# A change to a kernel

A Trainium2 kernel in Tile. Each change is traced through the code before it is run; then its result is given, and at the end why.

## The inputs

From the reference program:

~~~python
D_MODEL = 1024
BATCH = 1
SEQ = 512
DEPTH = 2
CHUNK = 128
A_HEADS = 4
A_HEAD_DIM = D_MODEL // 8
A_WIDTH = A_HEADS * A_HEAD_DIM
POOL_WINDOWS = (2, 4, 8, 16)
POOL_GROUPS = len(POOL_WINDOWS)
POOL_DIM = D_MODEL // 8
B_WIDTH = POOL_GROUPS * POOL_DIM
MIX_WIDTH = A_WIDTH + B_WIDTH
IN_WIDTH = 2 * A_WIDTH + B_WIDTH
CONV_DIM = D_MODEL
CONV_WIDTH = 31
FFN_DIM = ((8 * D_MODEL // 3 + 127) // 128) * 128
FFN_CONV_WIDTH = 3
DEEPNORM_ALPHA = (2 * DEPTH) ** 0.25
DEEPNORM_BETA = (8 * DEPTH) ** -0.25
ADA_INIT = 0.5
LN_EPS = 1e-5
N_EVEN = (DEPTH + 1) // 2
N_ODD = DEPTH // 2
kernel_name = "hybrid_sgu_pool_conformer_deepnorm_adaln"
_first_inputs = setup_inputs
_narrow_inputs = setup_inputs
~~~

The reference program's inputs, by name, type and shape:

~~~text
x: float32 [1, 512, 1024]
c: float32 [1, 1024]
mix_ada_w: float32 [2, 1024, 3072]
mix_ada_b: float32 [2, 3072]
mix_ln_g: float32 [2, 1024]
mix_ln_b: float32 [2, 1024]
ab_w_in: float32 [1, 1024, 1536]
ab_sgu_ln_g: float32 [1, 512]
ab_sgu_ln_b: float32 [1, 512]
ab_ws: float32 [1, 4, 128, 128]
ab_bs: float32 [1, 4, 128]
ab_pool_w: float32 [1, 4, 128, 128]
ab_pool_scale: float32 [1, 512]
ab_w_out: float32 [1, 1024, 1024]
cv_w_in: float32 [1, 1024, 2048]
cv_dw: float32 [1, 31, 1024]
cv_dw_b: float32 [1, 1024]
cv_ln_g: float32 [1, 1024]
cv_ln_b: float32 [1, 1024]
cv_w_out: float32 [1, 1024, 1024]
ffn_ada_w: float32 [2, 1024, 3072]
ffn_ada_b: float32 [2, 3072]
ffn_w_up: float32 [2, 1024, 5632]
ffn_dw: float32 [2, 3, 5632]
ffn_dw_b: float32 [2, 5632]
ffn_w_down: float32 [2, 2816, 1024]
ffn_ln_g: float32 [2, 1024]
ffn_ln_b: float32 [2, 1024]
~~~

## The kernel

This version passes the check below.

~~~python
from contextlib import ExitStack
import concourse.bass as bass
import concourse.tile as tile
from concourse import mybir
from concourse.masks import make_identity
F32 = mybir.dt.float32
F32R = mybir.dt.float32r
AF = mybir.ActivationFunctionType
ALU = mybir.AluOpType
P = 128
D = 1024
S = 512
KD = D // P
ST = S // P
FF = 2816
NF = FF // P
SPLIT = 12
ALPHA = 4.0 ** 0.25
EPS = 1e-5
TAPS = 31
HALO = TAPS // 2
WINDOWS = (2, 4, 8, 16)
PADW = 8
CONV = (
    ((0, 12),), ((0, 31),), ((0, 0),), ((0, 0),), ((0, 17),), ((0, 17), (0, 20),), ((31, 0), (22, 0),), ((26, 0), (0, 12),),
)
CONV_END = (0, 2, 1, 3, 6, 4, 5, 7)
V_TAPS, G_TAPS, D_TAPS = 14, 9, 10
V_STEP, G_STEP, T_STEP = 4, 4, 1
PRODS = 4
G_FILL, V_FILL, T_FILL = 4, 3, 22
V_AHEAD, V_BETWEEN = 4, 2
G_LATE = 2
X_FIRST, X_THEN = 5, 3
BACK = 5
LAST = 4
WAKE = 6, 24
ORDER = mybir.DependencyInfo(mybir.DependencyClass.NoSync, mybir.DependencyReason.DATA)
_COLS = {}
def _col_layout():
    at = 0
    for name, n in (
        ("ada_b", 4 * 24), ("ln_g", 3 * 8), ("ln_b", 3 * 8), ("ffn_dw", 2 * 3 * 44), ("ffn_dw_b", 2 * 44),
        ("pool_scale", 4), ("cv_dw", TAPS * 8), ("cv_dw_b", 8), ("cv_ln_g", 8), ("cv_ln_b", 8),
        ("sgu_g", 4), ("sgu_b", 4),
    ):
        _COLS[name] = (at, n)
        at += n
    return at
NCOL = _col_layout()
TW = S + 2 * PADW * 2
TAIL = 6
class _Flag:
    on = False
class _Engine:
    def __init__(self, engine, pin, flag):
        self.engine, self.pin, self.flag = engine, pin, flag
    def __getattr__(self, name):
        def call(*args, **kw):
            ins = getattr(self.engine, name)(*args, **kw)
            return self.pin(ins) if self.flag.on else ins
        return call
def body(ctx, tc, a):
    nc = tc.nc
    const = ctx.enter_context(tc.tile_pool(name="const", bufs=1))
    wp = ctx.enter_context(tc.tile_pool(name="wp", bufs=1))
    hp = ctx.enter_context(tc.tile_pool(name="hp", bufs=1))
    xp = ctx.enter_context(tc.tile_pool(name="xp", bufs=1, side="right"))
    tp = ctx.enter_context(tc.tile_pool(name="tmp", bufs=9, side="right"))
    sm = ctx.enter_context(tc.tile_pool(name="small", bufs=4, side="right"))
    pp = ctx.enter_context(tc.tile_pool(name="ps", bufs=8, space=bass.MemoryType.PSUM))
    def psum():
        return pp.tile([P, 512], F32, name="ps")
    def tmp(n=512, dtype=F32):
        return tp.tile([P, TW], dtype, name="t")[:, 0:n]
    in_order = _Flag()
    pin = tc.keep_in_program_order
    pool_order = _Flag()
    T, V, A, Q = (_Engine(e, pin, in_order) for e in (nc.tensor, nc.vector, nc.scalar, nc.sync))
    G = _Engine(nc.gpsimd, pin, pool_order)
    def behind(ins, other):
        if other is not None:
            tc.add_manual_dep(ins.ins, other.ins.name, ORDER, reason="issue order")
        return ins
    def fetch(dst, src):
        pin(Q.dma_start(dst, src))
    mhalf = const.tile([P, 1], F32, name="mhalf")
    G.memset(mhalf, -0.5)
    warm = const.tile([P, 1], F32, name="warm")
    A.activation(warm, mhalf, AF.Silu)
    cb = const.tile([P, D], F32, name="cb")
    crow = [tmp()[0:1] for _ in range(2)]
    for d in range(2):
        fetch(crow[d], a["c"][:, d * 512 : (d + 1) * 512])
    cols = const.tile([P, NCOL], F32, name="cols")
    ident = const.tile([P, P], F32, name="ident")
    make_identity(nc, ident)
    ones = const.tile([P, P], F32, name="ones")
    G.memset(ones, 1.0)
    def col(name, i, n=1):
        at, _ = _COLS[name]
        return cols[:, at + i : at + i + n]
    def load(src):
        w = xp.tile([P, 1024], F32, name="w", bufs=4)
        Q.dma_start(w, src)
        return w
    def split(src, after=None):
        return parts(load(src), after)
    def parts(w, after=None, eng=None, low_after=None, at=slice(0, 1024)):
        hi = wp.tile([P, 1024], F32R, name="whi", bufs=7)[:, at]
        lo = wp.tile([P, 1024], F32R, name="wlo", bufs=7)[:, at]
        w = w[:, at]
        if eng is None:
            behind(A.copy(hi, w), after)
        else:
            eng.tensor_copy(hi, w)
        behind(V.tensor_tensor(lo, w, hi.bitcast(F32), ALU.subtract), low_after)
        return hi, lo
    def ready(w, after=None):
        return w if isinstance(w, tuple) else split(w, after)
    dp = ctx.enter_context(tc.tile_pool(name="dram", bufs=1, space=bass.MemoryType.DRAM))
    kept = {}
    def keep(key, pair, n=1024):
        kept[key] = [dp.tile([P, 1024], F32, name=f"{part}_{'_'.join(map(str, key))}") for part in ("keephi", "keeplo")]
        for d, v in zip(kept[key], pair):
            Q.dma_start(d[:, 0:n], v[:, 0:n].bitcast(F32))
    def recall(key, n=1024):
        pair = tuple(wp.tile([P, 1024], F32R, name=name, bufs=7) for name in ("whi", "wlo"))
        for v, d in zip(pair, kept[key]):
            Q.dma_start(v[:, 0:n].bitcast(F32), d[:, 0:n])
        return pair
    def mm3(ps, lhs, rhs, start, stop, in_order=False):
        (lh, ll), (rh, rl) = lhs, rhs
        first = T.matmul(ps, lh, rh, start=start, stop=False)
        if in_order is True:
            pin(first)
        elif in_order:
            behind(first, in_order)
        T.matmul(ps, lh, rl, start=False, stop=False)
        T.matmul(ps, ll, rh, start=False, stop=stop)
    mods = [const.tile([P, 24], F32, name=f"mod{i}") for i in range(4)]
    def ada_dot(i, j, w, after=None):
        behind(V.tensor_tensor_reduce(w, w, cb, 1.0, 0.0, ALU.mult, ALU.add, mods[i][:, j : j + 1]), after)
    def ada_tile(i, j, after=None):
        ada_dot(i, j, load(a["ada"][i, j]), after)
    def ada_bias(i, j, n=1):
        V.tensor_tensor(mods[i][:, j : j + n], mods[i][:, j : j + n], col("ada_b", 24 * i + j, n), ALU.add)
    def gate_column(i):
        g = sm.tile([P, 8], F32, name="gcol")
        V.tensor_scalar(g, mods[i][:, 16:24], 1.0, 1.0 / ALPHA, ALU.add, ALU.mult)
        return g
    def gate_bcast(g):
        out = xp.tile([P, D], F32, name="gate", bufs=1)
        for h in range(2):
            ps = psum()
            for k in range(4):
                one = g[:, 4 * h + k : 4 * h + k + 1]
                T.transpose(ps[:, k * P : (k + 1) * P], one.broadcast_to([P, P]), ident)
            A.copy(out[:, h * 512 : (h + 1) * 512], ps)
        return out
    def affine(i, ln):
        ga = sm.tile([P, 8], F32, name="ga")
        be = sm.tile([P, 8], F32, name="be")
        V.tensor_scalar_add(ga, mods[i][:, 8:16], 1.0)
        V.tensor_tensor(be, ga, col("ln_b", 8 * ln, 8), ALU.mult)
        V.tensor_tensor(be, be, mods[i][:, 0:8], ALU.add)
        V.tensor_tensor(ga, ga, col("ln_g", 8 * ln, 8), ALU.mult)
        return ga, be
    x = [xp.tile([P, D], F32, name=f"x{s}") for s in range(ST)]
    def rstd_of(mv, eps):
        rs = sm.tile([P, 1], F32, name="rs")
        V.tensor_scalar_add(rs, mv[:, 1:2], eps)
        G.tensor_tensor(rs, rs, mhalf, ALU.pow)
        return rs
    def accumulate(s, d, ps, gate, eng):
        cs = slice(d * 512, (d + 1) * 512)
        t = tmp()
        V.tensor_tensor(t, ps, gate[:, cs], ALU.mult)
        eng.tensor_tensor(x[s][:, cs], x[s][:, cs], t, ALU.add)
    def ln_rows(ln, d, new=tmp):
        out = []
        for n in ("lng_rows", "lnb_rows"):
            t = new()
            tc.keep_in_program_order(A.dma_start(t, a[n][ln : ln + 1, d * 512 : (d + 1) * 512].partition_broadcast(P)))
            out.append(t)
        return out
    def new_h():
        return (hp.tile([P, KD, S], F32R, name="hhi", bufs=1), hp.tile([P, KD, S], F32R, name="hlo", bufs=1))
    def stats_half(s, d, st, after=None):
        op = V.bn_stats(st[:, 6 * d : 6 * d + 6], x[s][:, d * 512 : (d + 1) * 512])
        behind(op, after)
    def stats(s, st):
        mv = sm.tile([P, 2], F32, name="mv")
        pin(V.bn_aggr(mv, st))
        rs = sm.tile([P, 1], F32, name="rs")
        pin(V.tensor_scalar_add(rs, mv[:, 1:2], EPS / ALPHA**2))
        G.tensor_tensor(rs, rs, mhalf, ALU.pow)
        return mv, rs
    def to_psum(s):
        pss = []
        for g in range(2):
            ps = psum()
            for k in range(4):
                pin(T.transpose(ps[:, k * P : (k + 1) * P], x[s][:, (4 * g + k) * P : (4 * g + k + 1) * P], ident))
            pss.append(ps)
        return pss
    def modulate(s, pss, AB, h):
        ga, be = AB
        ss = slice(s * P, (s + 1) * P)
        ts = []
        for g in range(2):
            t = tmp()
            for k in range(4):
                kk = 4 * g + k
                o, i_ = t[:, k * P : (k + 1) * P], pss[g][:, k * P : (k + 1) * P]
                pin(A.activation(o, i_, AF.Identity, bias=be[:, kk : kk + 1], scale=ga[:, kk : kk + 1]))
            t = t.rearrange("p (k c) -> p k c", k=4)
            last = pin(A.copy(h[0][:, 4 * g : 4 * g + 4, ss], t))
            ts.append(t)
        return ts, last
    def low(s, ts, h):
        ss = slice(s * P, (s + 1) * P)
        for g in range(2):
            hi, lo = (v[:, 4 * g : 4 * g + 4, ss] for v in h)
            last = pin(V.tensor_tensor(lo, ts[g], hi.bitcast(F32), ALU.subtract))
        return last
    def finish_x(s, d, gb, eng=V, after=None):
        xd = x[s][:, d * 512 : (d + 1) * 512]
        behind(eng.tensor_tensor(xd, xd, gb[0], ALU.mult), after)
        eng.tensor_tensor(xd, xd, gb[1], ALU.add)
    def act_hi(ap_, t):
        hi = ap_.tile([P, S], F32R, name="ahi")
        A.copy(hi, t)
        return ap_, t, hi
    def act_lo(part):
        ap_, t, hi = part
        lo = ap_.tile([P, S], F32R, name="alo")
        V.tensor_tensor(lo, t, hi.bitcast(F32), ALU.subtract)
        return hi, lo
    def split_act(ap_, t):
        return act_lo(act_hi(ap_, t))
    def sl(pair, *idx):
        return tuple(v[idx] for v in pair)
    def out_one(ps, acts, w, k, s, nk, in_order=False, c0=0):
        n = ps.shape[-1]
        at = (k % 2) * 512 + c0
        act = acts[k]
        if isinstance(act, list):
            act, s = act[s // 2], s % 2
        mm3(ps, sl(act, slice(None), slice(s * P, (s + 1) * P)), sl(w, slice(None), slice(at, at + n)), k == 0, k == nk - 1, in_order)
    def out_half(acts, wsrc, d, gate, before=None, side=None):
        pss = [psum() for _ in range(ST)]
        nk = 2 * len(wsrc)
        for kp in range(nk // 2):
            w = ready(wsrc[kp])
            if side:
                side()
            for k in (2 * kp, 2 * kp + 1):
                if before:
                    before(k)
                for s in range(ST):
                    out_one(pss[s], acts, w, k, s, nk, before is not None)
        for s in range(ST):
            accumulate(s, d, pss[s], gate, G)
    def out_last(acts, wsrc, tail, ahead, cut=False, begun=0):
        sts = [sm.tile([P, 12], F32, name="st") for _ in range(begun, ST - cut)]
        for s in range(begun, ST - cut):
            stats_half(s, 0, sts[s - begun])
        if cut:
            sts.append(sm.tile([P, 24], F32, name="stc"))
            for c in range(2):
                V.bn_stats(sts[-1][:, 6 * c : 6 * c + 6], x[ST - 1][:, c * 256 : (c + 1) * 256])
        pss = [psum() for _ in range(begun, ST)]
        nk = len(acts)
        head = 0 if begun else nk - tail
        for kp in range(head // 2):
            w = ready(wsrc[kp])
            for k in (2 * kp, 2 * kp + 1):
                for s in range(ST):
                    out_one(pss[s], acts, w, k, s, nk)
        ws = {kp: ready(wsrc[kp]) for kp in range(head // 2, nk // 2)}
        ahead()
        for s in range(ST):
            if s < begun:
                yield s, None, None
                continue
            ps = pss[s - begun]
            if cut and s == ST - 1:
                ps = ps[:, 0:256], psum()[:, 0:256]
                for c in range(2):
                    for k in range(nk):
                        out_one(ps[c], acts, ws[k // 2], k, s, nk, k == 0, c * 256)
            else:
                for k in range(head, nk):
                    out_one(ps, acts, ws[k // 2], k, s, nk, k == head)
            yield s, ps, sts[s - begun]
    def take(s, ps, st, gate):
        parts = ps if isinstance(ps, tuple) else (ps,)
        n = 512 // len(parts)
        for i, ps in enumerate(parts):
            t = tmp(n)
            cs = slice(512 + i * n, 512 + (i + 1) * n)
            at = 6 * (len(parts) + i)
            pin(V.tensor_tensor(t, ps, gate[:, cs], ALU.mult))
            pin(V.tensor_tensor(x[s][:, cs], x[s][:, cs], t, ALU.add))
            pin(V.bn_stats(st[:, at : at + 6], x[s][:, cs]))
        return stats(s, st)
    def centre(s, mv, rs):
        for d in range(2):
            xd = x[s][:, d * 512 : (d + 1) * 512]
            pin(V.tensor_scalar(xd, xd, mv[:, 0:1], rs, ALU.subtract, ALU.mult))
    def to_next(acts, wsrc, gate, AB, srcs, begun=0):
        h = new_h()
        ws = []
        prev = None
        def ahead():
            ws.extend(ready(s_) for s_ in srcs[: 3 if begun else 4])
        for s, ps, st in out_last(acts, wsrc, TAIL, ahead, begun=begun):
            if prev is not None:
                pss = to_psum(prev)
            if ps is not None:
                mean = take(s, ps, st, gate)
            if prev is not None:
                ts, _ = modulate(prev, pss, AB, h)
            if ps is not None:
                centre(s, *mean)
            if prev is not None:
                low(prev, ts, h)
            prev = s
        n = len(srcs)
        ws.extend(ready(s_) for s_ in srcs[len(ws) :])
        pss = [psum() for _ in range(n)]
        for c0, c1 in ((0, 256), (256, 512)):
            for f in range(n):
                w = tuple(v.rearrange("p (k m) -> p k m", k=KD) for v in ws[f])
                for k in range(KD):
                    mm3(pss[f][:, c0:c1], sl(w, slice(None), k), sl(h, slice(None), k, slice(c0, c1)), k == 0, k == KD - 1)
                if c0 == 0 and f == 1:
                    pt = to_psum(prev)
                    ts, last = modulate(prev, pt, AB, h)
                    last = last, low(prev, ts, h)
        return h, pss, last
    def proj_tiles(h, srcs, after=None):
        out = []
        for s_ in srcs:
            w = tuple(v.rearrange("p (k m) -> p k m", k=KD) for v in ready(s_, after))
            ps = psum()
            for k in range(KD):
                mm3(ps, sl(w, slice(None), k), sl(h, slice(None), k), k == 0, k == KD - 1)
            out.append(ps)
        return out
    def conv3(l, f, ps):
        at = l * 132
        acc = tmp()
        A.activation(acc, ps, AF.Identity, bias=col("ffn_dw_b", l * 44 + f), scale=col("ffn_dw", at + 44 + f))
        V.scalar_tensor_tensor(acc[:, 1:S], ps[:, 0 : S - 1], col("ffn_dw", at + f), acc[:, 1:S], ALU.mult, ALU.add)
        V.scalar_tensor_tensor(acc[:, 0 : S - 1], ps[:, 1:S], col("ffn_dw", at + 88 + f), acc[:, 0 : S - 1], ALU.mult, ALU.add)
        return acc
    def ffn(ap_, l, h, ps4, last, mod_i, side, side_out=None):
        def pair(i, pg, pv):
            g = conv3(l, i, pg)
            v = conv3(l, NF + i, pv)
            gl = tmp()
            A.activation(gl, g, AF.Gelu_apprx_tanh)
            V.tensor_tensor(gl, gl, v, ALU.mult)
            return split_act(ap_, gl)
        w = a["ffn_up"]
        acts = []
        for i in range(NF):
            pg, pv = ps4[2 * i : 2 * i + 2] if i < 2 else proj_tiles(h, [w[l, 2 * i], w[l, 2 * i + 1]], last[0] if i < 5 else None)
            acts.append(pair(i, pg, pv))
            side(i)
            if i == 10:
                gate = gate_bcast(gate_column(mod_i))
            if i == SPLIT - 1:
                for d in range(2):
                    out_half(acts, [a["ffn_downA"][l, d, kp] for kp in range(SPLIT // 2)], d, gate, side=side_out)
                acts = []
        out_half(acts, [a["ffn_downB"][l, 0, kp] for kp in range((NF - SPLIT) // 2)], 0, gate, side=side_out)
        return acts, gate
    h = new_h()
    in_order.on = pool_order.on = True
    with tc.tile_pool(name="l0", bufs=1) as l0, tc.tile_pool(name="l0a", bufs=8) as ap_:
        vn = l0.tile([P, ST, 512], F32, name="vn")
        extra = l0.tile([P, D], F32, name="extra")
        bsb = l0.tile([P, 4, P], F32, name="bsb")
        wsT = l0.tile([P, 4, P], F32, name="wsT")
        pw = l0.tile([P, 4, P], F32, name="pw")
        w_in, wz, w_out = a["ab_in"], a["ab_inz"], a["ab_out"]
        band = l0.tile([P, 4, P + 4 * PADW], F32, name="band")
        sc1 = sm.tile([P, 8], F32, name="sc1")
        def project(k, w, xT):
            sck = sm.tile([P, 1], F32, name="sck")
            V.tensor_tensor(sck, mods[0][:, 8 + k : 9 + k], sc1[:, k : k + 1], ALU.add)
            ada_bias(0, k)
            if k:
                w = parts(w)
            A.activation(xT, xT, AF.Identity, bias=mods[0][:, k : k + 1], scale=sck)
            A.copy(h[0][:, k], xT)
            if not k:
                w = parts(w, eng=V)
            V.tensor_tensor(h[1][:, k], xT, h[0][:, k].bitcast(F32), ALU.subtract)
            hk = sl(h, slice(None), k)
            ops = [(vps[s], sl(hk, slice(None), slice(s * P, (s + 1) * P)), sl(w, slice(None), slice(512, 1024))) for s in range(ST)]
            ops += [(ups[f], sl(w, slice(None), slice(f * P, (f + 1) * P)), hk) for f in range(4)]
            if k:
                for ps, l_, r_ in ops:
                    mm3(ps, l_, r_, False, k == KD - 1)
                return
            for ps, l_, r_ in ops:
                T.matmul(ps, l_[0], r_[0], start=True, stop=False)
            for part in range(2):
                for n, (ps, l_, r_) in enumerate(ops):
                    h_low = part if n >= ST else 1 - part
                    T.matmul(ps, l_[h_low], r_[1 - h_low], start=False, stop=False)
        fetch(cols[:, 0:96], a["cols"][:, 0:96])
        V.tensor_scalar_add(sc1, col("ada_b", 8, 8), 1.0)
        wake = psum()
        for _ in range(WAKE[0]):
            T.transpose(wake[:, 0:P], ident, ident)
        for d in range(2):
            A.activation(crow[d], crow[d], AF.Silu)
        for d in range(2):
            ps = psum()
            T.matmul(ps, ones[0:1], crow[d], start=True, stop=True)
            (V.tensor_copy if d else A.copy)(cb[:, d * 512 : (d + 1) * 512], ps)
        for _ in range(WAKE[1]):
            T.transpose(wake[:, 0:P], ident, ident)
        vps = [psum() for _ in range(ST)]
        ups = [psum() for _ in range(4)]
        for k in range(KD):
            if k:
                w = load(w_in[k])
            for j in (8 + k, k):
                stage = x[(2 * k + (j < 8)) % 4]
                fetch(stage, a["ada"][0, j])
                ada_dot(0, j, stage)
            xT = tmp()
            fetch(xT, a["xT"][k])
            if k == 0:
                w = load(w_in[k])
            project(k, w, xT)
        A.activation(warm, mhalf, AF.Gelu_apprx_tanh)
        wzs = [split(wz[0])]
        fetch(wsT, a["wsT"])
        wzs.append(split(wz[1]))
        fetch(cols[:, 96:], a["cols"][:, 96:])
        fetch(bsb, a["bs"].partition_broadcast(P))
        def gate_load(*js):
            for j in js:
                fetch(x[j % 4], a["ada"][0, j])
        def gate_dot(*js):
            for j in js:
                ada_dot(0, j, x[j % 4])
        stages = [vn[:, 0:2].rearrange("p a b -> p (a b)"), vn[:, 2:4].rearrange("p a b -> p (a b)"), extra]
        def place(j):
            return stages[j % 7]
        def mod_load(*js):
            for j in js:
                fetch(place(j), a["ada"][1, j])
        def mod_dot(*js):
            for j in js:
                ada_dot(1, j, place(j))
        for s in range(ST):
            A.activation(vn[:, s], vps[s], AF.Gelu_apprx_tanh)
        us = []
        for f in range(4):
            u = tmp()
            A.activation(u, ups[f], AF.Gelu_apprx_tanh)
            us.append(u)
        py = psum()
        for hd in range(4):
            T.matmul(py[:, hd * P : (hd + 1) * P], ones, wsT[:, hd], start=True, stop=True)
        zps = [psum() for _ in range(ST)]
        def z_one(kp, k, s):
            mm3(zps[s], sl(h, slice(None), k, slice(s * P, (s + 1) * P)),
                sl(wzs[kp], slice(None), slice((k % 2) * 512, (k % 2 + 1) * 512)), k == 0, k == KD - 1)
        def z_proj(kp):
            for k in (2 * kp, 2 * kp + 1):
                for s in range(ST):
                    z_one(kp, k, s)
        wzs.append(load(wz[2]))
        gate_load(16, 17)
        wzs.append(load(wz[3]))
        gate_load(18, 19)
        wo = [load(w_out[0, 0])]
        mod_load(2)
        wo.append(load(w_out[0, 1]))
        z_proj(0)
        z_proj(1)
        mvs = []
        for s in range(ST):
            st = sm.tile([P, 6], F32, name="stv")
            mv = sm.tile([P, 2], F32, name="mv")
            V.bn_stats(st, vn[:, s])
            V.bn_aggr(mv, st)
            mvs.append((mv, rstd_of(mv, EPS)))
        wzs[2] = parts(wzs[2])
        for s, (mv, rs) in enumerate(mvs):
            nm = sm.tile([P, 1], F32, name="nm")
            V.scalar_tensor_tensor(nm, mv[:, 0:1], -1.0, rs, ALU.mult, ALU.mult)
            A.activation(vn[:, s], vn[:, s], AF.Identity, bias=nm, scale=rs)
        for hd in range(4):
            V.scalar_tensor_tensor(bsb[:, hd], py[:, hd * P : (hd + 1) * P], col("sgu_b", hd), bsb[:, hd], ALU.mult, ALU.add)
        gate_dot(16, 17)
        gate_load(20, 21)
        wzs[3] = parts(wzs[3])
        mixed = []
        for hd in range(4):
            ps = psum()
            for n_ in range(ST):
                T.matmul(ps[:, n_ * P : (n_ + 1) * P], vn[:, n_, hd * P : (hd + 1) * P], wsT[:, hd], start=True, stop=True)
            mixed.append(ps)
        acts = [None] * 8
        def sgu_gate(hd):
            ps, t = mixed[hd], us[hd]
            n_ = ps.rearrange("p (n q) -> p n q", n=ST)
            V.scalar_tensor_tensor(n_, n_, col("sgu_g", hd), bsb[:, hd : hd + 1, :].broadcast_to([P, ST, P]), ALU.mult, ALU.add)
            V.tensor_tensor(t, ps, t, ALU.mult)
            return act_hi(ap_, t)
        gate_dot(18, 19)
        gate_load(22, 23)
        fetch(band, a["band"])
        fetch(pw, a["pool_w"])
        wo[0] = parts(wo[0])
        mod_dot(2)
        mod_load(0, 1)
        gate_dot(20, 21)
        wo.append(load(w_out[0, 2]))
        mod_load(2 + 7)
        z_proj(2)
        p = [sgu_gate(0), sgu_gate(1)]
        wo[1] = parts(wo[1])
        wo.append(load(w_out[0, 3]))
        fetch(x[0], a["x"][0])
        acts[0], acts[1] = (act_lo(q) for q in p)
        p = [sgu_gate(2), sgu_gate(3)]
        gate_dot(22, 23)
        fetch(x[1], a["x"][1])
        ada_bias(0, 16, 8)
        g0 = gate_column(0)
        mod_dot(0, 1)
        acts[2], acts[3] = (act_lo(q) for q in p)
        zr = []
        for s in range(ST):
            for k in (6, 7):
                z_one(3, k, s)
            z = tmp()
            A.copy(z, zps[s])
            zr.append(z)
        def pool_mean(g):
            ps = psum()
            gs = slice(g * P, (g + 1) * P)
            wide = P + 2 * PADW
            for s in range(ST):
                b0 = s * P - PADW
                c0, c1 = max(b0, 0), min((s + 1) * P + PADW, S)
                for c, e in ((c0, c0 + 2 * PADW), (c0 + 2 * PADW, c1)) if s else ((c0, c1),):
                    T.matmul(ps[:, c:e], zr[s][:, gs], band[:, g, c - b0 : e - b0], start=s == 0, stop=False)
            for side, s, at in ((0, 0, 0), (1, ST - 1, S - PADW)):
                m = wide + side * PADW
                T.matmul(ps[:, at : at + PADW], zr[s][:, gs], band[:, g, m : m + PADW], start=False, stop=side == 1)
            t = tmp()
            A.copy(t, ps)
            return t
        def pool_mix(g, z):
            ps = psum()
            T.matmul(ps, pw[:, g], z, start=True, stop=True)
            t = tmp()
            A.mul(t, ps, col("pool_scale", g))
            return act_hi(ap_, t)
        stage = hp.tile([P, 4, D], F32, name="hlo", bufs=1)
        stages.extend(stage[:, i] for i in range(4))
        pss = [psum() for _ in range(ST)]
        def out0(*ks):
            for k in ks:
                for s in range(ST):
                    out_one(pss[s], order, wo[k // 2], k, s, 8)
        order = acts[0:4]
        out0(0, 1)
        mod_load(3, 4)
        mod_load(5, 6)
        mod_load(7, 8)
        wo[2] = parts(wo[2])
        mod_dot(9)
        wo[3] = parts(wo[3])
        m3, m2 = pool_mean(3), pool_mean(2)
        fetch(x[2], a["x"][2])
        wl = [load(w_out[1, 0])]
        mod_dot(3, 4)
        mod_load(10, 11)
        mod_dot(5)
        out0(2)
        p3, p2 = pool_mix(3, m3), pool_mix(2, m2)
        out0(3)
        mod_dot(6)
        wl.append(load(w_out[1, 1]))
        mod_load(12, 13)
        mod_dot(7)
        acts[7], acts[6] = act_lo(p3), act_lo(p2)
        wl[0] = parts(wl[0])
        wl.append(load(w_out[1, 2]))
        mod_dot(8)
        mod_load(14, 15)
        m1, m0 = pool_mean(1), pool_mean(0)
        mod_dot(10, 11)
        fetch(x[3], a["x"][3])
        wl[1] = parts(wl[1])
        wl.append(load(w_out[1, 3]))
        order = [acts[i] for i in (0, 1, 2, 3, 7, 6)]
        out0(4)
        mod_dot(12, 13)
        p1, p0 = pool_mix(1, m1), pool_mix(0, m0)
        out0(5)
        acts[5], acts[4] = act_lo(p1), act_lo(p0)
        wl[2] = parts(wl[2])
        up = [load(a["ffn_up"][0, j]) for j in range(2)]
        mod_dot(14, 15)
        wl[3] = parts(wl[3])
        up[0] = parts(up[0])
        order = [acts[i] for i in (0, 1, 2, 3, 7, 6, 5, 4)]
        out0(6, 7)
        up[1] = parts(up[1])
        ada_bias(1, 0, 16)
        ga_be = affine(1, 0)
        gate = gate_bcast(g0)
        for s in range(ST):
            accumulate(s, 0, pss[s], gate, G)
        in_order.on = pool_order.on = False
        h, ps4, last = to_next(order, wl, gate, ga_be, [*up, a["ffn_up"][0, 2], a["ffn_up"][0, 3]])
    todo = [(1, j) for j in range(16, 24)] + [(2, j) for j in range(24)] + [(3, j) for j in range(24)]
    gb = {}
    def deferred(ln, i):
        if i in (2, 5):
            gb[0] = ln_rows(ln, i // 3)
        if i in (3, 4, 6, 7):
            for s in ((0, 1) if i in (3, 6) else (2, 3)):
                finish_x(s, (i - 3) // 3, gb[0])
    first = last[1]
    todo_d = [(i, g) for i, tile_ in enumerate(CONV) for g in range((max(pe for pe, _ in tile_) + 7) // 8)]
    todo_w = [("cv_in", j) for j in range(4, 16)] + [("cv_out", d, kp) for kp in range(4) for d in range(2)]
    taps = col("cv_dw", 0, TAPS * KD)
    def diagonal(i, g):
        n = min(max(pe for pe, _ in CONV[i]) - 8 * g, 8)
        pair = tuple(wp.tile([P, 1024], F32R, name=name, bufs=7) for name in ("whi", "wlo"))
        for j in range(n):
            at = i * TAPS + 8 * g + j
            for v, t in zip(pair, (taps_hi, taps_lo)):
                G.tensor_scalar(v[:, j * P : (j + 1) * P], ident, t[:, at : at + 1].bitcast(F32), 0.0, ALU.mult, ALU.add)
        keep(("diag", i, g), pair, n * P)
    def ahead0():
        if todo_w:
            key = todo_w.pop(0)
            src = a[key[0]]
            for n in key[1:]:
                src = src[n]
            keep(key, split(src))
    def side0(i):
        deferred(0, i)
        if i == 2:
            A.copy(taps_hi, taps)
            V.tensor_tensor(taps_lo, taps, taps_hi.bitcast(F32), ALU.subtract)
        if i >= 9 and todo_d:
            diagonal(*todo_d.pop(0))
        if i in (13, 15, 17):
            ahead0()
        for _ in range(3 if i >= 2 else 0):
            if todo:
                m, j = todo.pop(0)
                ada_tile(m, j, first)
                if j == 23:
                    ada_bias(m, *((16, 8) if m == 1 else (0, 24)))
    with tc.tile_pool(name="taps", bufs=1, side="right") as tp_, tc.tile_pool(name="f0", bufs=12) as ap_:
        taps_hi = tp_.tile([P, TAPS * KD], F32R, name="taphi")
        taps_lo = tp_.tile([P, TAPS * KD], F32R, name="taplo")
        acts, gate = ffn(ap_, 0, h, ps4, last, 1, side0, ahead0)
        h, ps4, last = to_next(acts, [a["ffn_downB"][0, 1, kp] for kp in range((NF - SPLIT) // 2)], gate, affine(2, 1), [a["cv_in"][j] for j in range(4)])
        gbs = []
        for n in ("lng_rows", "lnb_rows"):
            w = xp.tile([P, 1024], F32, name="w", bufs=4)
            Q.dma_start(w, a[n][1:2, :].partition_broadcast(P))
            gbs.append(w)
    with tc.tile_pool(name="l1", bufs=1) as l1, tc.tile_pool(name="l1a", bufs=25) as ap_:
        def buf(n=S, dtype=F32):
            return ap_.tile([P, TW], dtype, name="a")[:, 0:n]
        cvs = [buf() for _ in range(KD)]
        now, later = ([[], [], []] for _ in range(2))
        second = buf()
        prods, nth = [buf() for _ in range(PRODS)], [0]
        todo_d, joins = [], ([], [])
        last_v, held, held_g = [None], [], []
        pool_order.on = True
        def tap(i, j):
            return col("cv_dw", i * TAPS + j)
        def conv_v(i, z, dst, js, cs, alone):
            sums = [acc[:, cs] for acc in accs[: 2 if len(js) > 5 else 1]]
            for n, j in enumerate(js):
                zj = z[:, j + cs.start : j + cs.stop]
                ps = sums[n % len(sums)]
                if n == 0 and alone:
                    op = V.tensor_scalar(ps, zj, tap(i, j), col("cv_dw_b", i), ALU.mult, ALU.add)
                elif n < len(sums):
                    op = V.tensor_scalar_mul(ps, zj, tap(i, j))
                else:
                    op = V.scalar_tensor_tensor(dst[:, cs] if n == len(js) - 1 else ps, zj, tap(i, j), ps, ALU.mult, ALU.add)
                if cs.start:
                    behind(op, held.pop(0) if held else last_v[0])
                last_v[0] = op
                yield
            if len(sums) > 1:
                last_v[0] = V.tensor_tensor(dst[:, cs], sums[len(js) % 2], dst[:, cs], ALU.add)
        def conv_g(i, z, js, cs):
            sums = [cvs[i][:, cs], second[:, cs]][: 2 if len(js) > 3 else 1]
            for n, j in enumerate(js):
                zj = z[:, j + cs.start : j + cs.stop]
                o = sums[n % len(sums)]
                if n == 0:
                    A.activation(o, zj, AF.Identity, bias=col("cv_dw_b", i), scale=tap(i, j))
                elif n < len(sums):
                    A.mul(o, zj, tap(i, j))
                else:
                    t = prods[nth[0] % len(prods)][:, cs]
                    nth[0] += 1
                    behind(A.mul(t, zj, tap(i, j)), held_g.pop(0) if held_g else None)
                    G.tensor_tensor(o, o, t, ALU.add)
                yield
            if len(sums) > 1:
                G.tensor_tensor(sums[0], sums[0], sums[1], ALU.add)
        def diagonals(i, out, n):
            for j in range(n):
                if j % 8 == 0:
                    group = recall(("diag", i, j // 8), min(n - j, 8) * P)
                out.append(sl(group, slice(None), slice(j % 8 * P, j % 8 * P + P)))
                yield
        def conv_t(i, zh, zl, diag, cs, n):
            ps = psum()[:, cs]
            for j in range(n):
                while len(diag) <= j:
                    advance(todo_d, 1)
                at = slice(j + cs.start, j + cs.stop)
                mm3(ps, diag[j], (zh[:, at], zl[:, at]), j == 0, j == n - 1, cs.start > 0)
                yield
            A.activation(cvs[i][:, cs], ps, AF.Identity, bias=col("cv_dw_b", i))
        def advance(jobs, n):
            while n and jobs:
                if next(jobs[0][1], jobs) is jobs:
                    jobs.pop(0)
                else:
                    n -= 1
        def glu(i, pa, pg):
            sig = tmp()
            sigmoid = A.activation(sig, pg, AF.Sigmoid)
            if i == KD - 1:
                behind(A.activation(warm, mhalf, AF.Silu), sigmoid)
            z = buf(S + 2 * HALO)
            G.memset(z[:, 0:HALO], 0.0)
            G.memset(z[:, HALO + S :], 0.0)
            product = V.tensor_tensor(z[:, HALO : HALO + S], pa, sig, ALU.mult)
            most = max(pe for pe, _ in CONV[i])
            if most:
                zh, zl = buf(S + 2 * HALO, F32R), buf(S + 2 * HALO, F32R)
                A.copy(zh, z)
                V.tensor_tensor(zl, z, zh.bitcast(F32), ALU.subtract)
                diag = []
                todo_d.append((i, diagonals(i, diag, most)))
            width = S // len(CONV[i])
            own = None
            for when, (pe, mine) in enumerate(CONV[i]):
                cs = slice(when * width, (when + 1) * width)
                jobs = (now, later)[when]
                if pe:
                    jobs[2].append((i, conv_t(i, zh, zl, diag, cs, pe)))
                if mine:
                    jobs[1].append((i, conv_g(i, z, range(mine), cs)))
                first = max(pe, mine)
                if first < TAPS:
                    if own is None:
                        own = buf() if any(map(sum, CONV[i])) else cvs[i]
                    jobs[0].append((i, conv_v(i, z, own if first else cvs[i], range(first, TAPS), cs, not first)))
                    if first:
                        joins[when].append((i, own, cs))
            return product
        def join(when, tiles):
            for i, acc, cs in [j for j in joins[when] if j[0] in tiles]:
                V.tensor_tensor(cvs[i][:, cs], acc[:, cs], cvs[i][:, cs], ALU.add)
            joins[when][:] = [j for j in joins[when] if j[0] not in tiles]
        rest = [(s, d) for s in range(ST) for d in range(2)]
        def finish(n, after):
            for s, d in rest[:n]:
                cs = slice(d * 512, (d + 1) * 512)
                finish_x(s, d, [w[:, cs] for w in gbs], V, after)
            del rest[:n]
        accs = [psum() for _ in range(2)]
        finish(X_FIRST, last[1])
        nxt = [recall(("cv_in", j)) for j in (4, 5)]
        for i in range(KD):
            if i < 2:
                pa, pg = ps4[2 * i], ps4[2 * i + 1]
            else:
                pa, pg = proj_tiles(h, nxt)
                if i == 4:
                    gate = gate_bcast(gate_column(2))
                if i + 1 < KD:
                    nxt = [recall(("cv_in", j)) for j in (2 * i + 2, 2 * i + 3)]
                advance(now[0], V_TAPS)
            product = glu(i, pa, pg)
            if i:
                advance(now[1], G_TAPS)
            else:
                finish(X_THEN, product)
            advance(todo_d, D_TAPS)
        st = sm.tile([P, ST, 24], F32, name="st4", bufs=1)
        mv = sm.tile([P, ST, 2], F32, name="mv4", bufs=1)
        rs = sm.tile([P, ST], F32, name="rs4", bufs=1)
        nm = sm.tile([P, ST], F32, name="nm4", bufs=1)
        rows = {}
        def by_rows(hf, n, chunks):
            per = KD // chunks
            for c in n:
                for s in (2 * hf, 2 * hf + 1):
                    g, k0 = c * per // 4, c * per % 4
                    if (g, s) not in rows:
                        rows[g, s] = psum()
                    for k in range(k0, k0 + per):
                        t = T.transpose(rows[g, s][:, k * P : (k + 1) * P], cvs[CONV_END[4 * g + k]][:, s * P : (s + 1) * P], ident)
                        if hf:
                            pin(t)
                    V.bn_stats(st[:, s, 6 * c : 6 * c + 6], rows[g, s][:, k0 * P : (k0 + per) * P])
        def normalise(hf):
            ss = (2 * hf, 2 * hf + 1)
            two = slice(2 * hf, 2 * hf + 2)
            for s in ss:
                V.bn_aggr(mv[:, s], st[:, s, 0 : 12 if hf else 24])
            V.tensor_scalar_add(rs[:, two], mv[:, two, 1], EPS)
            G.tensor_tensor(rs[:, two], rs[:, two], mhalf.broadcast_to([P, 2]), ALU.pow)
            V.scalar_tensor_tensor(nm[:, two], mv[:, two, 0], -1.0, rs[:, two], ALU.mult, ALU.mult)
            for s in ss:
                n0, n1 = tmp(), tmp()
                last = V.tensor_scalar(n0, rows[0, s], mv[:, s, 0:1], rs[:, s : s + 1], ALU.subtract, ALU.mult)
                A.activation(n1, rows[1, s], AF.Identity, bias=nm[:, s : s + 1], scale=rs[:, s : s + 1])
                rows[0, s], rows[1, s] = n0, n1
            return last
        acts = [[None, None] for _ in range(KD)]
        pairs, highs, lows = {}, [], []
        def back(n, hf):
            if n >= KD:
                return
            k = CONV_END[n]
            ps = psum()[:, 0:256]
            for e in range(2):
                pin(T.transpose(ps[:, e * P : (e + 1) * P], rows[n // 4, 2 * hf + e][:, (n % 4) * P : (n % 4 + 1) * P], ident))
            t = tmp(256)
            soft = pin(A.activation(t, ps, AF.Silu, bias=col("cv_ln_b", k), scale=col("cv_ln_g", k)))
            if n % 2 == 0:
                pairs[hf] = buf(S, F32R), buf(S, F32R)
            hi, lo = sl(pairs[hf], slice(None), slice((n % 2) * 256, (n % 2 + 1) * 256))
            highs.append(pin(A.copy(hi, t)))
            lows.append(V.tensor_tensor(lo, t, hi.bitcast(F32), ALU.subtract))
            acts[n][hf] = hi, lo
            if n == KD - 1 and hf:
                behind(A.activation(warm, mhalf, AF.Gelu_apprx_tanh), soft)
        while any(now):
            advance(now[0], V_STEP)
            advance(now[1], G_STEP)
            for _ in range(T_STEP):
                advance(todo_d, 1)
                advance(now[2], 1)
            if not rows and not any(i in CONV_END[:4] for jobs in now for i, _ in jobs):
                join(0, CONV_END[:4])
                by_rows(0, (0, 1), 4)
        advance(later[1], G_FILL)
        join(0, CONV_END)
        first_half = last_v[0]
        by_rows(0, (2, 3), 4)
        advance(later[0], V_FILL)
        normal = normalise(0)
        advance(later[2], T_FILL)
        for n in range(BACK):
            back(n, 0)
        while later[2]:
            advance(later[2], 1)
        wo = [[("cv_out", d, kp) for kp in range(4)] for d in range(2)]
        acc0 = [psum() for _ in range(2)]
        def out(acc, d, hf, k, es=(0, 1)):
            if len(wo[d][k // 2]) == 3:
                wo[d][k // 2] = recall(wo[d][k // 2])
            for e in es:
                out_one(acc[e], acts, wo[d][k // 2], k, 2 * hf + e, KD, True)
        for k in range(KD):
            back(k + BACK, 0)
            out(acc0, 0, 0, k)
        held += [normal] * V_AHEAD + [op for op in lows for _ in range(V_BETWEEN)]
        held_g += highs[:G_LATE] + [op for op in highs[G_LATE:] for _ in range(V_BETWEEN)]
        while any(later):
            advance(later[0], 2)
            advance(later[1], 1)
        for s in range(2):
            accumulate(s, 0, acc0[s], gate, G)
        join(1, CONV_END)
        acc1 = [psum() for _ in range(2)]
        by_rows(1, (0,), 2)
        for k in range(2):
            out(acc1, 1, 0, k)
        by_rows(1, (1,), 2)
        normalise(1)
        for k in range(2, 6):
            out(acc1, 1, 0, k)
        acc0 = [psum() for _ in range(2)]
        for n in range(BACK):
            back(n, 1)
        for k in range(KD):
            back(k + BACK, 1)
            out(acc0, 0, 1, k)
            if k == LAST:
                for s in range(2):
                    for kk in (6, 7):
                        out(acc1, 1, 0, kk, (s,))
                    st_ = sm.tile([P, 12], F32, name="st")
                    stats_half(s, 0, st_, lows[KD + LAST])
                    centre(s, *take(s, acc1[s], st_, gate))
        for s in range(2, ST):
            accumulate(s, 0, acc0[s - 2], gate, G)
        h, ps4, last = to_next(acts, wo[1], gate, affine(3, 2), [a["ffn_up"][1, j] for j in range(4)], 2)
    pool_order.on = False
    def side1(i):
        deferred(2, i)
        if i == NF - 1:
            gb[0] = ln_rows(3, 0), ln_rows(3, 1)
    with tc.tile_pool(name="f1", bufs=12) as ap_:
        acts, gate = ffn(ap_, 1, h, ps4, last, 3, side1)
        for s, ps, st in out_last(acts, [a["ffn_downB"][1, 1, kp] for kp in range((NF - SPLIT) // 2)], NF - SPLIT, lambda: None, True):
            mv, rs = take(s, ps, st, gate)
            for d in range(2):
                xd = x[s][:, d * 512 : (d + 1) * 512]
                V.scalar_tensor_tensor(xd, xd, mv[:, 0:1], gb[0][d][0], ALU.subtract, ALU.mult)
                V.scalar_tensor_tensor(xd, xd, rs, gb[0][d][1], ALU.mult, ALU.add)
                Q.dma_start(a["out"][s][:, d * 512 : (d + 1) * 512], xd)
def _bands():
    import numpy as np
    out = np.zeros((P, 4, P + 4 * PADW), np.float32)
    t, o = np.arange(P)[:, None], np.arange(-PADW, P + PADW)[None, :]
    for g, wd in enumerate(WINDOWS):
        h = wd // 2
        inside = (t >= o - h) & (t < o + h)
        first = o + h - np.maximum(o - h, 0)
        last = np.minimum(o + h, P) - (o - h)
        m = P + 2 * PADW
        out[:, g, 0:m] = inside / wd - (t == o)
        for e, (n, cs) in enumerate(((first, slice(PADW, 2 * PADW)), (last, slice(P, P + PADW)))):
            out[:, g, m + e * PADW : m + (e + 1) * PADW] = (inside[:, cs] * (1.0 / n[:, cs] - 1.0 / wd))
    return out
def _pack(i):
    import numpy as np
    def c(v):
        return np.ascontiguousarray(v)
    def column(v):
        v = np.asarray(v)
        return v.reshape(-1, P).T
    def tiles_T(w):
        return w.reshape(KD, P, -1, P).transpose(2, 1, 0, 3).reshape(-1, P, KD * P)
    def halves(w):
        n = w.shape[0] // 256
        return w.reshape(n, 2, P, 2, 512).transpose(3, 0, 2, 1, 4).reshape(2, n, P, 1024)
    i = {k: np.asarray(v) for k, v in i.items()}
    o = {}
    o["xT"] = c(i["x"][0].T.reshape(KD, P, S))
    o["x"] = c(i["x"][0].reshape(ST, P, D))
    o["c"] = c(i["c"].reshape(1, D))
    ada_w = [i["mix_ada_w"][0], i["ffn_ada_w"][0], i["mix_ada_w"][1], i["ffn_ada_w"][1]]
    ada_b = [i["mix_ada_b"][0], i["ffn_ada_b"][0], i["mix_ada_b"][1], i["ffn_ada_b"][1]]
    o["ada"] = c(np.stack([w.T.reshape(24, P, D) for w in ada_w]))
    lng = [i["mix_ln_g"][0], i["ffn_ln_g"][0], i["mix_ln_g"][1], i["ffn_ln_g"][1]]
    lnb = [i["mix_ln_b"][0], i["ffn_ln_b"][0], i["mix_ln_b"][1], i["ffn_ln_b"][1]]
    o["lng_rows"], o["lnb_rows"] = c(np.stack(lng)), c(np.stack(lnb))
    w = i["ab_w_in"][0]
    o["ab_in"] = c(w[:, :1024].reshape(KD, P, 1024))
    o["ab_inz"] = c(w[:, 1024:].reshape(4, 2, P, 512).transpose(0, 2, 1, 3).reshape(4, P, 1024))
    o["ab_out"] = c(halves(i["ab_w_out"][0][np.r_[0:512, 896:1024, 768:896, 640:768, 512:640]]))
    o["bs"] = c(i["ab_bs"][0].reshape(1, 4, P))
    o["wsT"] = c(i["ab_ws"][0].transpose(2, 0, 1))
    o["pool_w"] = c(i["ab_pool_w"][0].transpose(1, 0, 2))
    def pairs(w):
        t = tiles_T(w)
        n = t.shape[0] // 2
        return np.stack([t[:n], t[n:]], 1).reshape(2 * n, P, 1024)
    o["cv_in"] = c(pairs(i["cv_w_in"][0]))
    o["cv_out"] = c(halves(i["cv_w_out"][0].reshape(KD, P, D)[list(CONV_END)].reshape(D, D)))
    o["ffn_up"] = c(np.stack([pairs(w) for w in i["ffn_w_up"]]))
    o["ffn_downA"] = c(np.stack([halves(w[: SPLIT * P]) for w in i["ffn_w_down"]]))
    o["ffn_downB"] = c(np.stack([halves(w[SPLIT * P :]) for w in i["ffn_w_down"]]))
    o["band"] = _bands()
    parts = {
        "ada_b": np.concatenate([column(b) for b in ada_b], 1),
        "ln_g": np.concatenate([column(b) for b in lng[:3]], 1),
        "ln_b": np.concatenate([column(b) for b in lnb[:3]], 1),
        "ffn_dw": np.concatenate([column(t) for w in i["ffn_dw"] for t in w], 1),
        "ffn_dw_b": np.concatenate([column(b) for b in i["ffn_dw_b"]], 1),
        "pool_scale": column(i["ab_pool_scale"][0]),
        "cv_dw": i["cv_dw"][0].reshape(TAPS, KD, P).transpose(2, 1, 0).reshape(P, -1),
        "cv_dw_b": column(i["cv_dw_b"][0]),
        "cv_ln_g": column(i["cv_ln_g"][0]),
        "cv_ln_b": column(i["cv_ln_b"][0]),
        "sgu_g": column(i["ab_sgu_ln_g"][0]),
        "sgu_b": column(i["ab_sgu_ln_b"][0]),
    }
    o["cols"] = c(np.concatenate([parts[n] for n in _COLS], 1).astype(np.float32))
    return o
def kernel(**inputs):
    import concourse.bacc as bacc
    from concourse.bass_utils import run_bass_kernel_spmd
    arrays = _pack(inputs)
    nc = bacc.Bacc("TRN2", target_bir_lowering=False, num_devices=1)
    a = {n: nc.dram_tensor(f"in_{n}", v.shape, mybir.dt.from_np(v.dtype), kind="ExternalInput").ap() for n, v in arrays.items()}
    a["out"] = nc.dram_tensor("out_y", (ST, P, D), F32, kind="ExternalOutput").ap()
    with tile.TileContext(nc, schedule_with_timeline_sim=True) as tc, ExitStack() as ctx:
        body(ctx, tc, a)
    r = run_bass_kernel_spmd(nc, [{f"in_{n}": v for n, v in arrays.items()}], core_ids=[0])
    return r.results[0]["out_y"].reshape(1, S, D)
~~~

## The check

Each version is built for the chip and then run in the instruction-level simulator with its race detector on. The run must end, and the outputs must be finite and agree with the reference within bounds. A version can fail by a data race, a semaphore race, a deadlock, NaN or inf, wrong values, a read of memory that it has not written, or a refusal by the build. The simulator fills memory that was never written with NaN and refuses most reads of bytes that still belong to an earlier tile. Tile gives a tile its slot at its first write; tiles of one tag take their slots in the order in which the code first writes them, while other ready work may be reordered; a deadlock over slots is found when the kernel is built. The race detector takes semaphore waits and drains, with what follows from them, as order. Queue order serves between TensorE's matmuls and transposes, except in the row-tile case below; on another engine it does not order a compute instruction's write after an earlier compute instruction's read, whatever the distance. It also counts as data races, when nothing orders them, two engines on one PSUM bank and 32-partition quadrant, reads included; two matmuls from different row tiles of one tiling mode into one bank and quadrant; and two Pool instructions in which different Q7 cores both read or both write the same 16 partitions, the cores being counted from each operand's start partition. A wait on an engine's compute instruction covers its earlier compute instructions. Most reads of SBUF or PSUM bytes last written under another tensor's name are refused, padding included.

## Change 1, to the kernel above

~~~diff
--- before.py
+++ after.py
@@ -22,15 +22,15 @@
 WINDOWS = (2, 4, 8, 16)
 PADW = 8
 CONV = (
-    ((0, 12),), ((0, 31),), ((0, 0),), ((0, 0),), ((0, 17),), ((0, 17), (0, 20),), ((31, 0), (22, 0),), ((26, 0), (0, 12),),
+    ((0, 12),), ((0, 31),), ((0, 0),), ((0, 0),), ((0, 17),), ((0, 17), (0, 20),), ((31, 0), (22, 0),), ((28, 0), (0, 12),),
 )
 CONV_END = (0, 2, 1, 3, 6, 4, 5, 7)
 V_TAPS, G_TAPS, D_TAPS = 14, 9, 10
 V_STEP, G_STEP, T_STEP = 4, 4, 1
 PRODS = 4
-G_FILL, V_FILL, T_FILL = 4, 3, 22
-V_AHEAD, V_BETWEEN = 4, 2
-G_LATE = 2
+G_FILL, V_FILL, T_FILL = 4, 3, 12
+V_AHEAD, G_AHEAD, V_BETWEEN = 7, 5, 2
+G_LATE = 4
 X_FIRST, X_THEN = 5, 3
 BACK = 5
 LAST = 4
@@ -837,9 +837,9 @@
             for s in ss:
                 n0, n1 = tmp(), tmp()
                 last = V.tensor_scalar(n0, rows[0, s], mv[:, s, 0:1], rs[:, s : s + 1], ALU.subtract, ALU.mult)
-                A.activation(n1, rows[1, s], AF.Identity, bias=nm[:, s : s + 1], scale=rs[:, s : s + 1])
+                last_a = A.activation(n1, rows[1, s], AF.Identity, bias=nm[:, s : s + 1], scale=rs[:, s : s + 1])
                 rows[0, s], rows[1, s] = n0, n1
-            return last
+            return last, last_a
         acts = [[None, None] for _ in range(KD)]
         pairs, highs, lows = {}, [], []
         def back(n, hf):
@@ -873,12 +873,10 @@
         first_half = last_v[0]
         by_rows(0, (2, 3), 4)
         advance(later[0], V_FILL)
-        normal = normalise(0)
+        normal, normal_a = normalise(0)
         advance(later[2], T_FILL)
         for n in range(BACK):
             back(n, 0)
-        while later[2]:
-            advance(later[2], 1)
         wo = [[("cv_out", d, kp) for kp in range(4)] for d in range(2)]
         acc0 = [psum() for _ in range(2)]
         def out(acc, d, hf, k, es=(0, 1)):
@@ -890,7 +888,9 @@
             back(k + BACK, 0)
             out(acc0, 0, 0, k)
         held += [normal] * V_AHEAD + [op for op in lows for _ in range(V_BETWEEN)]
-        held_g += highs[:G_LATE] + [op for op in highs[G_LATE:] for _ in range(V_BETWEEN)]
+        while later[2]:
+            advance(later[2], 1)
+        held_g += [normal_a] * G_AHEAD + highs[:G_LATE] + [op for op in highs[G_LATE:] for _ in range(V_BETWEEN)]
         while any(later):
             advance(later[0], 2)
             advance(later[1], 1)
~~~

### Trace

**Step 1. The hunks.**
- `CONV[7]`'s first half goes from (26, 0) to (28, 0): two more TensorE taps and two fewer VectorE taps. It touches the `diag` DRAM pairs, the `whi`/`wlo` groups and `accs`.
- `T_FILL` goes 22 to 12, `V_AHEAD` 4 to 7, `G_LATE` 2 to 4, and `G_AHEAD = 5` is new.
- `normalise` also returns the last ScalarE activation, and its caller unpacks two values.
- `while later[2]` moves from before the `out(acc0, 0, 0, k)` loop to after it. It touches one PSUM tile, the diagonals of tile 6, and `zh`/`zl` of tile 6 in pool `l1a` (tag `a`, 25 slots).
- `held_g` gains five `normal_a` entries in front.

**Step 2. Do the 28 taps agree everywhere?** `todo_d` counts `(28 + 7) // 8 = 4` groups, as (26 + 7) // 8 did. Group 3 builds `min(28 - 24, 8) = 4` blocks and keeps 512 columns, and `recall` reads `min(28 - 24, 8) * P = 512`. `conv_v` receives `range(28, 31)`, three taps. With `len(js) > 5` false there is one sum, and n = 2 writes `dst[:, cs]`. The 31 taps are covered once each.

**Step 3. Are the return values used correctly?** `normalise(1)` ignores its result. `normalise(0)` is unpacked into `normal, normal_a`. `held` takes the VectorE instruction and `held_g` the ScalarE one, so each order edge joins instructions of one engine. Legal.

**Step 4. What is in `later[2]`?** Only `CONV[6][1] = (22, 0)` has TensorE taps in a second half, so there is one job of 22 taps. Formerly `advance(later[2], 22)` issued all 22 before any `back`. Now taps 0 to 11 come first, and taps 12 to 21 come after the whole k = 0..7 loop. Its `mm3(..., cs.start > 0)` pins each tap's first matmul. `out` passes `in_order=True`, so those first matmuls are pinned too. On TensorE, tap 12 therefore follows `out` k = 7.

**Step 5. PSUM and weights while that job is open.** PSUM holds `accs` 2, the conv tile 1 and `acc0` 2, which leaves three banks for `back`. The `whi` tag holds groups 1 and 2 of tile 6 plus four `wo[0]` pairs, six of seven. The pairs `wo[1]` come after the job ends. Neither runs out.

**Step 6. Does tag `a` have room?** Tiles live when the first-half `back` calls begin:
- `cvs`: 8, all read again by `by_rows(1, ...)`.
- `second`: 1, and `prods`: 4, both used by the later `conv_g` jobs.
- `z` of tiles 5, 6 and 7: 3, each with second-half taps.
- `own` of tiles 5 and 7: 2, read by `join(1, ...)`. `own` of tile 6 has no slot yet, because `conv_v` writes `dst` first at its last tap.

That is 18. `zh` and `zl` of tile 6 are still read by taps 12 to 21, so the total is 20. `zh`/`zl` of tile 7 are finished after the first half.

`back` takes `pairs[hf] = buf(S, F32R), buf(S, F32R)` at n = 0, 2, 4, 6. Pair n = 0 makes 22 and pair n = 2 makes 24. The high tile of n = 4 makes 25, and its low tile would be the 26th. `lows[4]` is the instruction that first writes that tile, so it needs a release.

**Step 7. Can tile 6's `zh`/`zl` be released?** Their last readers are taps 12 to 21, pinned behind `out` k = 4..7. `out` at k = 4 reads `acts[4][0]`, whose low part is written by `lows[4]`. That path waits on itself.

**Step 8. Can `z` of tile 6 be released?** Its remaining readers are the VectorE taps `range(22, 31)`, nine of them. `held` is 7 × `normal`, then each low twice. Tile 5 has 11 taps; `V_FILL` issued 3, so 8 remain and take 7 × `normal` and `lows[0]`. Tile 6 then takes lows 0, 1, 1, 2, 2, 3, 3, 4, 4. Its eighth and ninth taps sit behind `lows[4]`, so this release also waits for the blocked instruction.

**Step 9. Can `z` of tile 5 be released?** Its VectorE taps finish behind `lows[0]`. Its ScalarE job has 20 taps; `G_FILL` issued n = 0..3 and 16 remain. `held_g` is 5 × `normal_a`, highs 0 to 3 once, then highs 4, 5, 6, 7 twice. Entries 10 and 11 are `highs[4]`, 12 and 13 `highs[5]`, 14 and 15 `highs[6]`, and 16 `highs[7]`. `highs[6]` first writes the high tile of pair n = 6. First writes of one tag keep code order, so it comes after the low tile of n = 4 and needs another slot besides. This release waits as well.

**Step 10. The others.** `z` of tile 7 waits for jobs behind those of tile 5. `second` and `prods` serve tile 7 too. `own` 5 and 7 wait for `join(1)`, and `cvs` for the second-half transposes. None is free earlier.

**Step 11. Does the count also condemn the earlier order?** There the 22 taps came before `back`, so `zh`/`zl` leave and 18 remain. Three pairs give 24 and the high tile of n = 6 gives 25. Only the low tile of n = 6 must wait. `highs[6]` and `highs[7]` write the high tile already held. The old `held_g` (2 + 12 = 14 entries) asks nothing beyond `highs[7]`, so tile 5's ScalarE taps finish and `z` of tile 5 is released. The old order therefore gets through with that one slot, and the two added live tiles remove exactly this way out.

**Step 12. Weighing.** The new scalars, the 28 taps, PSUM and weight slots hold up. The slots of tag `a` form a cycle: `lows[4]` needs a slot, and every holder's release follows `lows[4]` or a later first write. The edges are order edges and pins that the scheduler must honour, so this does not depend on timing. The forecast is a deadlock over slots, found when the kernel is built. The remaining doubt is an off-by-one in the live count.

Verdict before the run: it deadlocks (chance of passing: 8 in 100).

### Result

The version deadlocked.

~~~text
DeadlockException: Deadlock detected!
Tile w_6771 (needed by I-6772, InstDMACopy from kernel.py::60) is waiting for a slot of tag 'w' (without tag= or offset=, a tile's tag is its name) of pool 'xp' (bufs=4); all of that tag's slots are held by w_6350, w_6356, w_6362, w_6510.
Tile whi_6141 (needed by I-6143, InstDMACopy from kernel.py::60) is waiting for a slot of tag 'whi' (without tag= or offset=, a tile's tag is its name) of pool 'wp' (bufs=7); all of that tag's slots are held by whi_5364, whi_5462, whi_5871, whi_5903, whi_5919, whi_5935, whi_6100.
Tile wlo_6142 (needed by I-6144, InstDMACopy from kernel.py::60) is waiting for a slot of tag 'wlo' (without tag= or offset=, a tile's tag is its name) of pool 'wp' (bufs=7); all of that tag's slots are held by wlo_5365, wlo_5463, wlo_5872, wlo_5904, wlo_5920, wlo_5936, wlo_6101.
Tile a_5859 (needed by I-5861, InstTensorTensor from kernel.py::60) is waiting for a slot of tag 'a' (without tag= or offset=, a tile's tag is its name) of pool 'l1a' (bufs=25); all of that tag's slots are held by a_4790, a_4791, a_4792, a_4793, a_4794, a_4795, a_4796, a_4797, a_4798, a_4799, a_4800, a_4801, a_4802, a_5237, a_5241, a_5333, a_5337, a_5338, a_5436, a_5444, a_5826, a_5827, a_5842, a_5843, a_5858.
If the tiles on a line above must be live at the same time, raise bufs= for their tag or give some of them another tag.
  line 1015, in kernel: with tile.TileContext(nc, schedule_with_timeline_sim=True) as tc, ExitStack() as ctx:
~~~

## Trying a fix

Steps 6 and 7 found it: `a_5859` is the low tile of pair n = 4, and the 25 holders include `a_5337` and `a_5338`, tile 6's `zh` and `zl`. The remaining taps must precede `out` k = 4. The `w`, `whi` and `wlo` lines likely only follow.

~~~diff
--- before.py
+++ after.py
@@ -888,7 +888,6 @@
             back(k + BACK, 0)
             out(acc0, 0, 0, k)
+            advance(later[2], 3)
         held += [normal] * V_AHEAD + [op for op in lows for _ in range(V_BETWEEN)]
-        while later[2]:
-            advance(later[2], 1)
         held_g += [normal_a] * G_AHEAD + highs[:G_LATE] + [op for op in highs[G_LATE:] for _ in range(V_BETWEEN)]
         while any(later):
~~~

Ten taps at three per turn end after `out` k = 3, which needs only lows 0 to 3. Tile 6's `zh` and `zl` then leave, so `lows[4]` gets a slot and 18 live tiles remain beside the pairs. The low tile of n = 6 waits for `z` of tile 5, whose 16 ScalarE taps wait for nothing beyond `highs[7]`. PSUM stays at five held banks plus three. A hidden race in the other retuned order edges is the remaining risk. Chance of passing: 85 in 100.

The patched version passed the check.

The pass confirms that ending taps 12 to 21 after `out` k = 3 breaks the cycle; the patched version was not run on a chip. No run tested the new `held_g` or the 28 taps alone. "must precede `out` k = 4" is too strong: another released slot could also serve. The patch cures the fault for the check and gives up running ten taps after the whole loop. Draining them all at k = 3 should free the same slots.

## Why change 1 failed

The slot rule decides: a tile gets its slot at its first write and, with all 25 slots held as the message shows, only after some holder's last use. With the code's pins and order edges it closes a cycle, since no holder could be released before the blocked write.

Before change 1, `T_FILL = 22` issued every second-half TensorE tap of tile 6 before the first `back`; the drain that followed the five `back` calls had no tap left and only issued the job's closing `A.activation`, which reads the PSUM tile and not `zh` or `zl`. Tile 6's `zh` and `zl` were therefore free before the pairs needed their slots.

On a chip. The build stops while the instructions are being ordered, so no program exists and nothing reaches a chip.

The trace in hindsight. Steps 6 and 7 decided it, and steps 8 to 10 closed the other releases; the message's 25 holders settle the doubt about an off-by-one. Step 5 is false in "The pairs `wo[1]` come after the job ends. Neither runs out": the message lists seven `whi` holders and a waiting `whi_6141`; beside two diagonal groups and four `wo[0]` pairs, the seventh is likely a `wo[1]` pair fetched early. Step 12 repeats it with "weight slots hold up". The wait is likely a side effect of the cycle, which the pass bears out, since the patch left the weight slots as they were. Step 11 describes the order before change 1. Its count of 18 fits the patched version, which keeps `T_FILL = 12`, `G_AHEAD = 5` and the new `held_g`, only once taps 12 to 21 have run; until then the low tile of n = 4 waits there too.

To carry over. When pinned work is moved behind a loop that allocates from a fixed tag, count the tiles its unread operands keep live at each first write in that loop. Then check whether each holder's last reader is itself ordered behind the blocked write.
